# A change to a kernel

A Trainium2 kernel in Tile for eight cores. Each change is traced through the code before it is run; then its result is given, and at the end why.

## The inputs

From the reference program:

~~~python
D_MODEL = 1024
BATCH = 1
SEQ = 1024
DEPTH = 1
GRID_W = 64
HEAD_DIM = 64
NA_HEADS = 4
NA_ROWS_MAX = 8
NA_COLS = 16
SWA_Q_HEADS = 8
SWA_KV_HEADS = 2
SWA_WINDOW = 128
SWA_BLOCK = 128
POOL_WINDOWS = (2, 4, 8, 16)
POOL_GROUP_DIM = 64
D_A = NA_HEADS * HEAD_DIM
D_B = SWA_Q_HEADS * HEAD_DIM
D_BKV = SWA_KV_HEADS * HEAD_DIM
D_C = len(POOL_WINDOWS) * POOL_GROUP_DIM
D_MIX = D_A + D_B + D_C
D_IN = 3 * D_A + D_B + 2 * D_BKV + D_C
N_GROUPS = 4
EXPERTS_PER_GROUP = 8
N_EXPERTS = N_GROUPS * EXPERTS_PER_GROUP
TOP_K_INNER = 2
D_EXPERT = 256
RMS_EPS = 1e-6
kernel_name = 'hybrid_natten_swa_pool_hmoe_encoder'
_drawn_inputs = setup_float32
def setup_float32(seed: int = 0) -> dict:
    key = jax.random.key(0)
    ks = jax.random.split(key, 17)
    n = jax.random.normal
    f32 = jnp.float32
    return {
        'x': n(ks[0], (BATCH, SEQ, D_MODEL), f32),
        'norm1_g': 1.0 + 0.05 * n(ks[1], (DEPTH, D_MODEL), f32),
        'w_in': n(ks[2], (DEPTH, D_MODEL, D_IN), f32) * D_MODEL ** -0.5,
        'nat_bias': 0.2 * n(ks[3], (DEPTH, NA_HEADS, 2 * NA_ROWS_MAX - 1, 2 * NA_COLS - 1), f32),
        'swa_sink': n(ks[4], (DEPTH, SWA_Q_HEADS), f32),
        'pool_w': n(ks[5], (DEPTH, len(POOL_WINDOWS), POOL_GROUP_DIM, POOL_GROUP_DIM), f32) * POOL_GROUP_DIM ** -0.5,
        'pool_scale': 1.0 + 0.1 * n(ks[6], (DEPTH, D_C), f32),
        'w_out': n(ks[7], (DEPTH, D_MIX, D_MODEL), f32) * D_MIX ** -0.5,
        'norm2_g': 1.0 + 0.05 * n(ks[8], (DEPTH, D_MODEL), f32),
        'router_g_w': n(ks[9], (DEPTH, D_MODEL, N_GROUPS), f32) * D_MODEL ** -0.5,
        'router_g_b': 0.01 * n(ks[10], (DEPTH, N_GROUPS), f32),
        'router_e_w': n(ks[11], (DEPTH, D_MODEL, N_EXPERTS), f32) * D_MODEL ** -0.5,
        'router_e_b': 0.01 * n(ks[12], (DEPTH, N_EXPERTS), f32),
        'expert_w_gate': n(ks[13], (DEPTH, N_EXPERTS, D_MODEL, D_EXPERT), f32) * D_MODEL ** -0.5,
        'expert_w_up': n(ks[14], (DEPTH, N_EXPERTS, D_MODEL, D_EXPERT), f32) * D_MODEL ** -0.5,
        'expert_w_down': n(ks[15], (DEPTH, N_EXPERTS, D_EXPERT, D_MODEL), f32) * D_EXPERT ** -0.5,
        'final_g': 1.0 + 0.05 * n(ks[16], (D_MODEL,), f32),
    }
def setup_float32(seed=0):
    import zlib
    import numpy as np
    out = dict(_drawn_inputs(seed))
    spreads = {}
    factors = {'swa_sink': 2.83, 'router_g_b': 3.567, 'router_e_b': 5.039}
    for name, (base, spread) in spreads.items():
        noise = np.random.default_rng([zlib.crc32(name.encode()), seed]).standard_normal(out[name].shape)
        drawn = base * np.exp(spread * noise) if base else spread * noise
        out[name] = __import__('jax').numpy.asarray(drawn.astype(out[name].dtype))
    for name, factor in factors.items():
        out[name] = (out[name] * factor).astype(out[name].dtype)
    return out
def setup_inputs():
    return {k: jnp.asarray(v).astype(jnp.bfloat16) for k, v in setup_float32(0).items()}
~~~

## The kernel

This version passes the check below. Parts that the changes do not touch are left out, as marked.

~~~python
# ... lines 1 to 6 stand in the diff
ALU = mybir.AluOpType
ACT = mybir.ActivationFunctionType
AX = mybir.AxisListType
NEG = -1.0e30
C = 22
H2 = C // 2
G8 = [list(range(8))]
def input_shard_spec():
    return {}
def _bf16(a):
    import ml_dtypes
    return np.ascontiguousarray(a.astype(ml_dtypes.bfloat16))
def _tables():
    absd = np.full((8, 128, 384), 1.0e30, np.float32)
    nam = np.full((8, 2, 64, 74), NEG, np.float32)
    pa = np.zeros((8, 128, 4, 128), np.float32)
    pe = np.zeros((8, 128, 4, 128), np.float32)
    cs = np.clip(np.arange(64) - 8, 0, 48)
    for c in range(8):
        bs = min(max(c - 1, 0), 5)
        bn = min(max(c - 2, 0), 3)
# ... lines 28 to 38 left out
        for g, w in enumerate((2, 4, 8, 16)):
            for t in range(128):
                T = c * 128 + t
                lo, hi = max(T - w // 2, 0), min(T + w // 2, 1024)
                inv = 1.0 / (hi - lo)
                for s in range(lo, hi):
                    if c * 128 <= s < c * 128 + 128:
                        pa[c, s - c * 128, g, t] += inv
# ... lines 47 to 49 left out
                pa[c, t, g, t] -= 1.0
    return absd, nam.reshape(8, 128, 74), pa.reshape(8, 128, 512), np.concatenate([pe[..., 0:8], pe[..., 120:128]], axis=3).reshape(8, 128, 64)
def kernel(tc, ins, outs):
    nc = tc.nc
    V, S, P, T, Y = nc.vector, nc.scalar, nc.gpsimd, nc.tensor, nc.sync
# ... lines 55 to 58 left out
    pa_d = nc.inline_tensor(_bf16(pa_h), name="pa")
    pe_d = nc.inline_tensor(_bf16(pe_h), name="pe")
    eye = np.eye(128, dtype=np.float32)
    edge = np.concatenate([eye[:, 0:8], eye[:, 120:128]], axis=1)
    tri_d = nc.inline_tensor(_bf16(np.concatenate([np.triu(np.ones((128, 128), np.float32)), edge], axis=1)), name="tri")
    cst = np.concatenate([eye, np.tile(np.arange(1, C + 1, dtype=np.float32), (128, 1)), np.tile(np.arange(8, dtype=np.float32), (128, 1))], axis=1)
# ... lines 65 to 67 left out
    eg, eu, ed = ins["expert_w_gate"][0], ins["expert_w_up"][0], ins["expert_w_down"][0]
    with (
        tc.sbuf_pool(name="cp", bufs=1) as cp,
        tc.sbuf_pool(name="wk", bufs=2) as wk,
        tc.psum_pool(name="ps", bufs=1) as ps,
    ):
        def pA(shape, dt=F32, name="pA"):
            return ps.tile(shape, dt, name=name, tag="A", bufs=4)
        def pT(shape, dt=F32, name="pT"):
            return ps.tile(shape, dt, name=name, tag="T", bufs=2)
        def pO(shape, dt=F32, name="pO"):
            return ps.tile(shape, dt, name=name, tag="O", bufs=2)
        def sb(shape, dt, name, tag=None):
            return cp.tile(shape, dt, name=name, tag=tag or name)
# ... lines 82 to 85 left out
        def after(dma, earlier, kind=mybir.DependencyClass.Sync):
            tc.add_manual_dep(dma.ins, earlier.ins.name, mybir.DependencyInfo(kind, mybir.DependencyReason.DATA))
        with tc.manual_schedule():
            kvb = sb([128, 256], BF, "kvb")
            kva = sb([128, 512], BF, "kva_own")
            kvb_all = sb([128, 8, 256], BF, "kvb_all")
            kva_all = sb([128, 8, 512], BF, "kva_all")
            ue_all = sb([128, 256], BF, "ue_all")
            oT = sb([128, 8, 128], BF, "oT")
            with tc.collective(replica_groups=G8, shared_outs=[kvb_all[:], kva_all[:], ue_all[:]], sems=3) as cc:
                NOSYNC = mybir.DependencyClass.NoSync
                wkvb = sb([128, 8, 256], BF, "wkvb")
                wkva = sb([128, 2, 8, 256], BF, "wkva")
                wqb = sb([128, 8, 512], BF, "wqb")
                wqa = sb([128, 8, 256], BF, "wqa")
                wcu = sb([128, 8, 256], BF, "wcu")
                xo = sb([128, 1024], BF, "xo")
                cstt = sb([128, 128 + C + 8], F32, "cstt")
                idf = cstt[:, 0:128]
                iotaC = cstt[:, 128 : 128 + C]
                iota8 = cstt[:, 128 + C : 128 + C + 8]
                S.dma_start(out=cstt[:], in_=cst_d[:, :])
                grow = sb([18, 128], BF, "grow")
                S.dma_start(out=grow[0:8], in_=ins["norm1_g"][0].rearrange("(c p) -> c p", p=128))
                wload(S, wkvb, 1280, 256, 0, 4)
                warm = sb([128, 1], F32, "warm")
                V.memset(warm[:], 0.0)
                S.activation(out=warm[:], in_=warm[:], func=ACT.Exp)
                pid = Y.partition_id()
                Y.dma_start(out=xo[:], in_=x[bass.ds(pid * 128, 128), :])
                wload(Y, wkvb, 1280, 256, 4, 8)
                absd = sb([128, 384], BF, "absd")
                Y.dma_start(out=absd[:], in_=absd_d[bass.ds(pid, 1)].rearrange("o p f -> p (o f)"))
                wload(Y, wqb, 768, 512, 0, 4)
                wload(Y, wqb, 768, 512, 4, 8)
                wload(Y, wkva[:, 0], 256, 256)
                nb = sb([4, 15, 31], BF, "nb")
                S.dma_start(out=nb[:], in_=ins["nat_bias"][0])
                sink = sb([128, 8], BF, "sink")
                S.dma_start(out=sink[:], in_=bass.AP(ins["swa_sink"][0:1, :].tensor, 0, [[0, 128], [1, 8]]))
                namt = sb([128, 74], BF, "namt")
                Y.dma_start(out=namt[:], in_=nam_d[bass.ds(pid, 1)].rearrange("o p f -> p (o f)"))
                vpid = V.partition_id()
                zero = sb([128, 512], BF, "zero")
                V.memset(zero[:], 0.0)
                nhalf = sb([128, 1], F32, "nhalf")
# ... lines 132 to 141 stand in the diff
                qn = sb([128, 4, 128], BF, "qn")
                V.memset(qs[:], 0.0)
# ... lines 144 to 151 stand in the diff
                gtp1 = pT([128, 8], BF, "gtp1")
                T.transpose(gtp1[:], grow[0:8], idb[0:8, 0:8])
                g1f = sb([128, 8], F32, "g1f")
                V.tensor_copy(out=g1f[:], in_=gtp1[:])
                def rstd_of(parts, n, name):
                    m = sb([n, 1], F32, name + "m")
                    if len(parts) == 1:
                        P.tensor_scalar(out=m[:], in0=parts[0], scalar1=1e-6, scalar2=None, op0=ALU.add)
                    else:
                        P.tensor_scalar(out=m[:], in0=parts[0], scalar1=parts[1], scalar2=1e-6, op0=ALU.add, op1=ALU.add)
                    r = sb([n, 1], F32, name)
                    P.tensor_tensor(out=r[:], in0=m[:], in1=nhalf[0:n], op=ALU.pow)
                    return r
                junk = sb([128, 1024], BF, "junk")
                ss1 = sb([128, 1], F32, "ss1")
                S.activation(out=junk[:], in_=xo[:], func=ACT.Square, scale=1.0 / 32.0, accum_out=ss1[:])
                rs1 = rstd_of([ss1[:]], 128, "rs1")
                hT = sb([128, 8, 128], BF, "hT")
                xTr = sb([128, 8, 128], BF, "xTr")
                for hh in range(2):
                    xtp = pT([128, 4, 128], BF, "xtp")
                    for k in range(4):
                        T.transpose(xtp[:, k], xo[:, 512 * hh + 128 * k : 512 * hh + 128 * k + 128], idb[:])
                    V.tensor_tensor(out=hT[:, 4 * hh : 4 * hh + 4], in0=xtp[:], in1=g1f[:, 4 * hh : 4 * hh + 4].unsqueeze(2).broadcast_to([128, 4, 128]), op=ALU.mult)
                    S.copy(out=xTr[:, 4 * hh : 4 * hh + 4], in_=xtp[:])
                V.tensor_copy(out=pb[:, 3:18, 17:48], in_=nb[:, :, ::-1])
                Y.dma_start(out=scr[:, :, :], in_=pb[:])
                diag = sb([128, 128], F32, "diag")
                V.tensor_scalar(out=diag[:], in0=idf, scalar1=rs1[:], scalar2=None, op0=ALU.mult)
                kpb = pA([128, 128], name="kpb")
                for k in range(8):
                    T.matmul(kpb[:], lhsT=wkvb[:, k, 0:128], rhs=hT[:, k], start=k == 0, stop=k == 7)
                rbp = pA([128, 128], F32, "rbp")
                T.matmul(rbp[:], lhsT=onesf[:], rhs=diag[:], start=True, stop=True)
                vpb = pA([128, 128], name="vpb")
                for k in range(8):
                    T.matmul(vpb[:], lhsT=hT[:, k], rhs=wkvb[:, k, 128:256], start=k == 0, stop=k == 7)
                rb = sb([128, 128], F32, "rb")
                V.tensor_copy(out=rb[:], in_=rbp[:])
                kvb_k = V.tensor_tensor(out=kvb[:, 0:128], in0=kpb[:], in1=rb[:], op=ALU.mult)
                kvb_v = S.activation(out=kvb[:, 128:256], in_=vpb[:], func=ACT.Copy, scale=rs1[:])
                inc = cc.remote_dma_broadcast_einops(kvb_all[:], kvb[:], remote_sem=cc.sems[0], repeat="R p f -> S p R f")
                cc.wait_inc(cc.sems[0], inc, acquire=[kvb_all[:]])
                second = [wload(Y, wkva[:, 1], 512, 256), wload(Y, wqa, 0, 256)]
                btr = sb([128, 4, 640], BF, "btr")
                d0 = 9 - ((pid >= 1) + (pid >= 2) + (pid >= 6) + (pid >= 7)) * 2
                for i in range(2):
                    base = scr[0, bass.ds(d0 - i, 12), :]
                    src = bass.AP(base.tensor, base.offset + 33, [[1, 64], [21 * 64, 4], [1, 640]])
                    second.append(Y.dma_start(out=btr[64 * i : 64 * i + 64], in_=src))
# ... lines 202 to 205 left out
                P.tensor_tensor(out=nam[:], in0=namt[:, 0:64].unsqueeze(1).broadcast_to([128, 10, 64]), in1=namt[:, 64:74].unsqueeze(2).broadcast_to([128, 10, 64]), op=ALU.add)
                nsink = sb([128, 8], F32, "nsink")
                V.tensor_scalar(out=nsink[:], in0=sink[:], scalar1=-1.0, scalar2=None, op0=ALU.mult)
                bias_s = sb([128, 8, 384], BF, "bias_s")
                for h in range(8):
                    V.tensor_scalar(out=bias_s[:, h], in0=absd[:], scalar1=-(2.0 ** -(h + 1)), scalar2=None, op0=ALU.mult)
                sinkf = sb([128, 8], F32, "sinkf")
                V.tensor_copy(out=sinkf[:], in_=sink[:])
                for kvh in range(2):
                    qp = pA([128, 2, 128], name="qp")
                    for m in range(2):
                        for k in range(8):
                            mm = 2 * kvh + m
                            T.matmul(qp[:, m], lhsT=wqb[:, k, 128 * mm : 128 * mm + 128], rhs=hT[:, k], start=k == 0, stop=k == 7)
                    for half in range(2):
                        o = qs[64 * kvh : 64 * kvh + 64, 4 * kvh : 4 * kvh + 4].rearrange("p (m t) f -> p t m f", t=2)[:, half]
                        V.scalar_tensor_tensor(out=o, in0=qp[64 * half : 64 * half + 64], scalar=0.125, in1=rb[64 * half : 64 * half + 64].unsqueeze(1).broadcast_to([64, 2, 128]), op0=ALU.mult, op1=ALU.mult)
# ... lines 223 to 225 left out
                V.tensor_copy(out=ksw[:], in_=kvb_all[:, bass.ds(bs, 3)])
                evac = []
                def natten_k():
                    kpa = pO([128, 2, 128], name="kpa")
# ... lines 230 to 233 left out
                def natten_v():
                    vpa = pO([128, 256], name="vpa")
# ... lines 236 to 238 left out
                def natten_send(kpa, vpa):
                    evac.append(V.tensor_tensor(out=kva[:, 0:256].rearrange("p (a b) -> p a b", a=2), in0=kpa[:], in1=rb[:].unsqueeze(1).broadcast_to([128, 2, 128]), op=ALU.mult))
                    evac.append(S.activation(out=kva[:, 256:512], in_=vpa[:], func=ACT.Copy, scale=rs1[:]))
                    inc = cc.remote_dma_broadcast_einops(kva_all[:], kva[:], remote_sem=cc.sems[1], repeat="R p f -> S p R f")
                    cc.wait_inc(cc.sems[1], inc, acquire=[kva_all[:]])
                def natten_q():
                    qpa = pA([128, 2, 128], name="qpa")
                    for m in range(2):
                        for k in range(8):
                            T.matmul(qpa[:, m], lhsT=wqa[:, k, 128 * m : 128 * m + 128], rhs=hT[:, k], start=k == 0, stop=k == 7)
                    for half in range(2):
                        r = slice(64 * half, 64 * half + 64)
                        o = qn[r].rearrange("p (m t) f -> p t m f", t=2)[:, half]
                        V.scalar_tensor_tensor(out=o, in0=qpa[r], scalar=0.125, in1=rb[r].unsqueeze(1).broadcast_to([64, 2, 128]), op0=ALU.mult, op1=ALU.mult)
                kna = sb([128, 5, 512], BF, "kna")
                bias_n = sb([128, 4, 640], BF, "bias_n")
                def natten_bias(h):
                    P.tensor_tensor(out=bias_n[:, h].rearrange("p (a b) -> p a b", a=10), in0=btr[:, h].rearrange("p (a b) -> p a b", a=10)[:, :, ::-1], in1=nam[:], op=ALU.add)
                later = []
                def late(out_, in_):
                    later.append(Y.dma_start(out=out_, in_=in_))
                tri = sb([128, 144], BF, "tri")
                pa = sb([128, 4, 128], BF, "pa")
# ... lines 262 to 264 left out
                wo = sb([128, 8, 1024], BF, "wo")
                rb_ = sb([128, 36], BF, "rbias")
                wg = [sb([128, 8, 256], BF, f"wg{e}") for e in range(4)]
                wu = [sb([128, 8, 256], BF, f"wu{e}") for e in range(4)]
                wd = [sb([128, 2, 1024], BF, f"wd{e}") for e in range(4)]
                gf = sb([128, 1024], BF, "gf")
                def w_out_load(hh):
                    late(wo[:, 2 * hh : 2 * hh + 2], w_out[256 * hh : 256 * hh + 256].rearrange("(c p) n -> p c n", p=128))
                def loads():
                    late(tri[:], tri_d[:, :])
                    late(wcu[:], w_in[:, 1536:1792].rearrange("(c p) n -> p c n", p=128))
                    late(grow[8:16], ins["norm2_g"][0].rearrange("(c p) -> c p", p=128))
                    late(grow[16:18], ins["pool_scale"][0].rearrange("(c p) -> c p", p=128))
                    late(pa[:], pa_d[bass.ds(pid, 1)].rearrange("o p f -> p (o f)"))
# ... lines 279 to 302 left out
                g2f, pscf = gcol[:, 8:16], gcol[:, 16:18]
# ... lines 304 to 308 left out
                def pool_edges():
# ... lines 310 to 312 left out
                    inc = cc.remote_dma_broadcast_einops(ue_all[:], ue[:], remote_sem=cc.sems[2], repeat="R p f -> S (R p) f")
                    cc.wait_inc(cc.sems[2], inc, acquire=[ue_all[:]])
# ... lines 315 to 333 left out
                def softmax(parts, bias, init, cols, pout):
                    sneg = wk.tile([128, 640], F32, name="sneg", tag="sneg", bufs=3)
# ... lines 336 to 342 left out
                def scores_s(pair):
# ... lines 344 to 346 left out
                    for i in range(2):
                        sp = pA([128, 384], name="sp")
                        T.matmul(sp[:], lhsT=qs[:, 2 * pair + i], rhs=ksw[:, :, 0:128], start=True, stop=True)
                        sps.append(sp)
                    for i in range(2):
                        h = 2 * pair + i
                        softmax([sps[i][:]], bias_s[:, h], nsink[:, h : h + 1], [4 + h], pr[:, 384 * i : 384 * i + 384])
                def scores_n(h):
                    pr = wk.tile([128, 768], BF, name="pr", tag="pr", bufs=4)
                    probs[4 + h] = pr
                    kc = 128 * (h // 2)
                    spa = pA([128, 384], name="spa")
                    spb = pA([128, 256], name="spb")
                    T.matmul(spa[:], lhsT=qn[:, h], rhs=kna[:, 0:3, kc : kc + 128], start=True, stop=True)
                    T.matmul(spb[:], lhsT=qn[:, h], rhs=kna[:, 3:5, kc : kc + 128], start=True, stop=True)
                    softmax([spa[:], spb[:]], bias_n[:, h], 3.0e38, [12 + h, h], pr[:, 0:640])
                def turned(pair):
                    ptp = pT([128, 6, 128], BF, "ptp")
                    for b in range(6 if pair < 4 else 5):
                        T.transpose(ptp[:, b], probs[pair][:, 128 * b : 128 * b + 128], idb[:])
                    return ptp
                def evacuated(ptp, nblk, on_act):
                    pt = wk.tile([128, 6, 128], BF, name="pt", tag="pt", bufs=2)
                    if on_act:
                        S.copy(out=pt[:, 0:nblk], in_=ptp[:, 0:nblk])
# ... lines 372 to 374 left out
                def values_s(pair, ptp):
                    pt = evacuated(ptp, 6, False)
                    if pair == 0:
                        outp["s"] = pO([128, 8, 64], name="op_s")
# ... lines 379 to 382 left out
                def values_n(h, ptp):
                    pt = evacuated(ptp, 5, h % 2 == 0)
                    if h == 0:
                        outp["n"] = pO([128, 4, 64], name="op_n")
                    for b in range(5):
                        T.matmul(outp["n"][:, h], lhsT=pt[:, b], rhs=kna[:, b, 256 + 64 * h : 320 + 64 * h], start=b == 0, stop=b == 4)
                def normalized(o, lo, n):
                    V.reciprocal(out=rden[:, lo : lo + n], in_=den[:, lo : lo + n])
                    V.tensor_tensor(out=osb[:, 64 * lo : 64 * (lo + n)].rearrange("p (a b) -> p a b", b=64), in0=o[:], in1=rden[:, lo : lo + n].unsqueeze(2).broadcast_to([128, n, 64]), op=ALU.mult)
                def transposed_out(lo, n):
                    otp = pT([128, 4, 128], BF, "otp")
                    for m in range(n // 2):
                        T.transpose(otp[:, m], osb[:, 64 * lo + 128 * m : 64 * lo + 128 * m + 128], idb[:])
                    V.tensor_copy(out=oT[:, lo // 2 : (lo + n) // 2], in_=otp[:, 0 : n // 2])
                dl = {}
                def project(n, ks):
                    if n not in dl:
                        dl[n] = (pO, pA)[n]([128, 512], name="dl")
                    for k in ks:
                        T.matmul(dl[n][:], lhsT=oT[:, k], rhs=wo[:, k, 512 * n : 512 * n + 512], start=k == 2, stop=k == 1)
# ... lines 403 to 418 left out
                V.tensor_copy(out=kna[:, :, 0:256], in_=kva_all[:, bass.ds(bn, 5), 0:256])
                ppid = P.partition_id()
                pbn = (ppid >= 3) + (ppid >= 4) + (ppid >= 5)
                P.tensor_copy(out=kna[:, :, 256:512], in_=kva_all[:, bass.ds(pbn, 5), 256:512])
# ... lines 423 to 431 left out
                V.tensor_tensor(out=es[:], in0=nm[:, 4:12], in1=sinkf[:], op=ALU.add)
                S.activation(out=es[:], in_=es[:], func=ACT.Exp)
                t0 = turned(4)
                scores_n(2)
                V.tensor_tensor(out=den[:, 4:12], in0=den[:, 4:12], in1=es[:], op=ALU.add)
# ... lines 437 to 441 left out
                gtp = pT([128, 18], BF, "gtp")
                T.transpose(gtp[:], grow[:], idb[0:18, 0:18])
# ... lines 444 to 452 left out
                pool_out()
                transposed_out(0, 4)
                for n in range(2):
                    project(n, (6, 7, 0, 1))
            wrf = sb([128, 8, 36], F32, "wrf")
            whl = sb([128, 8, 72], BF, "whl")
            P.tensor_tensor(out=wrf[:], in0=wr[:], in1=g2f.unsqueeze(2).broadcast_to([128, 8, 36]), op=ALU.mult)
            P.tensor_copy(out=whl[:, :, 0:36], in_=wrf[:])
            P.tensor_tensor(out=whl[:, :, 36:72], in0=wrf[:], in1=whl[:, :, 0:36], op=ALU.subtract)
            x2 = sb([128, 1024], F32, "x2")
            dlb = sb([128, 1024], BF, "dlb")
            ss2 = sb([128, 2], F32, "ss2")
            dTt = sb([128, 8, 128], BF, "dTt")
            dtp = [pT([128, 4, 128], BF, "dtp") for _ in range(2)]
            for n in range(2):
                cols = slice(512 * n, 512 * n + 512)
                V.tensor_tensor(out=x2[:, cols], in0=dl[n][:], in1=xo[:, cols], op=ALU.add)
                S.activation(out=junk[:, 0:512], in_=x2[:, cols], func=ACT.Square, scale=1.0 / 32.0, accum_out=ss2[:, n : n + 1])
                V.tensor_copy(out=dlb[:, cols], in_=dl[n][:])
                for k in range(4):
# ... lines 473 to 478 stand in the diff
                    T.matmul(lgp[:], lhsT=xTr[:, k], rhs=whl[:, k, 36 * j : 36 * j + 36], start=(j == 0 and k == 0), stop=False)
            V.tensor_copy(out=dTt[:, 4:8], in_=dtp[1][:])
            rs2 = rstd_of([ss2[:, 0:1], ss2[:, 1:2]], 128, "rs2")
            for k in range(8):
                for j in range(2):
                    T.matmul(lgp[:], lhsT=dTt[:, k], rhs=whl[:, k, 36 * j : 36 * j + 36], start=False, stop=(j == 1 and k == 7))
            h2 = sb([128, 1024], BF, "h2")
            S.activation(out=h2[:], in_=x2[:], func=ACT.Copy, scale=rs2[:])
            lg = sb([128, 36], F32, "lg")
# ... lines 488 to 673 stand in the diff
~~~

## The check

Each version is built for the chip and then run in the instruction-level simulator with its race detector on. The run must end, and the outputs must be finite and agree with the reference within bounds. A version can fail by a data race, a semaphore race, a deadlock, NaN or inf, wrong values, a read of memory that it has not written, or a refusal by the build. The simulator fills memory that was never written with NaN and refuses most reads of bytes that still belong to an earlier tile. Tile gives a tile its slot at its first write; tiles of one tag take their slots in the order in which the code first writes them, while other ready work may be reordered; a deadlock over slots is found when the kernel is built.

## Change 1, to the kernel above

~~~diff
--- before.py
+++ after.py
@@ -1,6 +1,7 @@
 import numpy as np
 import concourse.bass as bass
 from concourse import mybir
+from concourse.libnrt import PhysicalAddress, get_dma_mask_from_physical, logical_to_physical_core_id
 F32 = mybir.dt.float32
 BF = mybir.dt.bfloat16
 U32 = mybir.dt.uint32
@@ -132,10 +133,10 @@
                 P.memset(nhalf[:], -0.5)
                 onesf = sb([128, 128], F32, "onesf")
                 P.memset(onesf[:], 1.0)
+                onesb = sb([128, 1], BF, "onesb")
+                P.memset(onesb[:], 1.0)
                 l8 = sb([128, 8], F32, "l8")
                 V.memset(l8[:], NEG)
-                wts = sb([128, 2], F32, "wts")
-                V.memset(wts[:], 1.0)
                 pb = sb([4, 21, 64], BF, "pb")
                 P.memset(pb[:], 0.0)
                 qs = sb([128, 8, 128], BF, "qs")
@@ -144,8 +145,6 @@
                 P.memset(qn[:], 0.0)
                 idb = sb([128, 128], BF, "idb")
                 V.tensor_copy(out=idb[:], in_=idf)
-                iota_u = sb([128, 8], U32, "iota_u")
-                V.tensor_copy(out=iota_u[:], in_=iota8)
                 wup = pO([128, 512], name="wup")
                 for i in range(7):
                     T.matmul(wup[:], lhsT=zero[:, 0:128], rhs=zero[:], start=True, stop=True)
@@ -473,6 +472,10 @@
                     T.transpose(dtp[n][:, k], dlb[:, 512 * n + 128 * k : 512 * n + 128 * k + 128], idb[:])
                 if n == 0:
                     S.copy(out=dTt[:, 0:4], in_=dtp[0][:])
+            def awake(n):
+                idle = pO([128, 512], name="idle")
+                for i in range(n):
+                    T.matmul(idle[:], lhsT=zero[:, 0:128], rhs=zero[:], start=True, stop=True)
             lgp = pA([128, 36], name="lgp")
             for j in range(2):
                 for k in range(8):
@@ -488,186 +491,198 @@
             V.scalar_tensor_tensor(out=l8[:, 0:4], in0=lgp[:, 0:4], scalar=rs2[:], in1=rb_[:, 0:4], op0=ALU.mult, op1=ALU.add)
             V.scalar_tensor_tensor(out=lg[:, 4:36], in0=lgp[:, 4:36], scalar=rs2[:], in1=rb_[:, 4:36], op0=ALU.mult, op1=ALU.add)
             gm = sb([128, 8], F32, "gm")
-            gi = sb([128, 8], U32, "gi")
-            V.max_with_indices(out_max=gm[:], out_indices=gi[:], in_=l8[:])
-            ohg = sb([128, 4], F32, "ohg")
-            V.tensor_tensor(out=ohg[:], in0=iota_u[:, 0:4], in1=gi[:, 0:1].broadcast_to([128, 4]), op=ALU.is_equal)
-            ohgb = ohg[:].unsqueeze(2).broadcast_to([128, 4, 8])
-            lsel = sb([128, 4, 8], F32, "lsel")
-            V.tensor_tensor(out=lsel[:], in0=lg[:, 4:36].rearrange("p (a b) -> p a b", a=4), in1=ohgb, op=ALU.mult)
-            es8 = sb([128, 8], F32, "es8")
-            V.tensor_reduce(out=es8[:], in_=lsel[:].rearrange("p a b -> p b a"), axis=AX.X, op=ALU.add)
+            V.max(out=gm[:], in_=l8[:])
+            pen = sb([128, 4], F32, "pen")
+            V.tensor_scalar(out=pen[:], in0=l8[:, 0:4], scalar1=gm[:, 0:1], scalar2=NEG, op0=ALU.is_lt, op1=ALU.mult)
+            lm = sb([128, 32], F32, "lm")
+            V.tensor_tensor(out=lm[:].rearrange("p (a b) -> p a b", a=4), in0=lg[:, 4:36].rearrange("p (a b) -> p a b", a=4), in1=pen[:].unsqueeze(2).broadcast_to([128, 4, 8]), op=ALU.add)
             em = sb([128, 8], F32, "em")
-            ei = sb([128, 8], U32, "ei")
-            V.max_with_indices(out_max=em[:], out_indices=ei[:], in_=es8[:])
-            oh8 = sb([128, 2, 8], F32, "oh8")
-            V.tensor_tensor(out=oh8[:], in0=iota_u[:].unsqueeze(1).broadcast_to([128, 2, 8]), in1=ei[:, 0:2].unsqueeze(2).broadcast_to([128, 2, 8]), op=ALU.is_equal)
-            m8 = sb([128, 8], F32, "m8")
-            V.tensor_tensor(out=m8[:], in0=oh8[:, 0], in1=oh8[:, 1], op=ALU.add)
+            V.max(out=em[:], in_=lm[:])
             Mb = sb([128, 32], BF, "Mb")
-            V.tensor_tensor(out=Mb[:].rearrange("p (a b) -> p a b", a=4), in0=ohgb, in1=m8[:].unsqueeze(1).broadcast_to([128, 4, 8]), op=ALU.mult)
+            V.tensor_scalar(out=Mb[:], in0=lm[:], scalar1=em[:, 1:2], scalar2=None, op0=ALU.is_ge)
+            awake(5)
             posp = pT([128, 32], name="posp")
             T.matmul(posp[:], lhsT=tri[:, 0:128], rhs=Mb[:], start=True, stop=True)
+            novp = pT([1, 32], name="novp")
+            T.matmul(novp[:], lhsT=onesb[:], rhs=Mb[:], start=True, stop=True)
             pos = sb([128, 32], F32, "pos")
             V.tensor_tensor(out=pos[:], in0=posp[:], in1=Mb[:], op=ALU.mult)
+            ngm = sb([128, 1], F32, "ngm")
+            S.mul(ngm[:], gm[:, 0:1], -1.0)
+            nem = sb([128, 1], F32, "nem")
+            S.mul(nem[:], em[:, 0:1], -1.0)
+            gex = sb([128, 4], F32, "gex")
+            gsum = sb([128, 1], F32, "gsum")
+            S.activation(out=gex[:], in_=l8[:, 0:4], func=ACT.Exp, bias=ngm[:], accum_out=gsum[:])
+            eex = sb([128, 32], F32, "eex")
+            S.activation(out=eex[:], in_=lm[:], func=ACT.Exp, bias=nem[:])
             D = sb([128, 32, C], BF, "D")
-            for hh in range(2):
+            def onehot(j):
                 V.tensor_tensor(
-                    out=D[:, 16 * hh : 16 * hh + 16], in0=pos[:, 16 * hh : 16 * hh + 16].unsqueeze(2).broadcast_to([128, 16, C]),
-                    in1=iotaC.unsqueeze(1).broadcast_to([128, 16, C]), op=ALU.is_equal,
+                    out=D[:, 8 * j : 8 * j + 8], in0=pos[:, 8 * j : 8 * j + 8].unsqueeze(2).broadcast_to([128, 8, C]),
+                    in1=iotaC.unsqueeze(1).broadcast_to([128, 8, C]), op=ALU.is_equal,
                 )
             xr_all = sb([128, 4, 8, 8, C], BF, "xr_all", "wkva")
-            xg_v = sb([128, 2, 8, 8, C], BF, "xg_v", "kva_all")
-            xg_s = sb([128, 2, 8, 8, C], BF, "xg_s", "bias_s")
+            xg_a = sb([128, 2, 8, 8, C], BF, "xg_a", "kva_all")
+            xg_b = sb([128, 2, 8, 8, C], BF, "xg_b", "bias_s")
             xr = [xr_all[:, j] for j in range(4)]
-            xg = [(xg_v, xg_s)[j % 2][:, j // 2] for j in range(4)]
+            xg = [(xg_a, xg_b)[j // 2][:, j % 2] for j in range(4)]
+            onehot(0)
+            onehot(1)
             with tc.collective(replica_groups=G8, shared_outs=[xr_all[:]], sems=4) as cc:
-                for jj in range(2):
+                incs = []
+                for j in range(4):
                     for k in range(8):
+                        gp = pA([128, 8, C], name="gp")
+                        T.matmul(gp[:], lhsT=h2[:, 128 * k : 128 * k + 128], rhs=D[:, 8 * j : 8 * j + 8], start=True, stop=True)
+                        if k % 2:
+                            S.activation(out=xg[j][:, :, k], in_=gp[:], func=ACT.Copy, scale=g2f[:, k : k + 1])
+                        else:
+                            V.tensor_scalar(out=xg[j][:, :, k], in0=gp[:], scalar1=g2f[:, k : k + 1], scalar2=None, op0=ALU.mult)
+                    incs.append(cc.remote_dma_broadcast_einops(
+                        xr[j].rearrange("p s k c -> p s (k c)"), xg[j].rearrange("p s k c -> p s (k c)"),
+                        remote_sem=cc.sems[j], rearrange="R p S f -> S p R f",
+                    ))
+                    if j < 2:
+                        onehot(j + 2)
+                    if j == 0:
+                        novf = sb([1, 1], F32, "novf")
+                        V.tensor_reduce(out=novf[:], in_=novp[:], axis=AX.X, op=ALU.max)
+                        nov = sb([1, 1], U32, "nov")
+                        V.tensor_copy(out=nov[:], in_=novf[:])
+                for j in range(4):
+                    cc.wait_inc(cc.sems[j], incs[j], acquire=[xr[j]])
+            ew = sb([128, 32], F32, "ew")
+            esum = sb([128, 1], F32, "esum")
+            V.tensor_tensor_reduce(out=ew[:], in0=eex[:], in1=Mb[:], scale=1.0, scalar=0.0, op0=ALU.mult, op1=ALU.add, accum_out=esum[:])
+            wden = sb([128, 1], F32, "wden")
+            V.tensor_tensor(out=wden[:], in0=esum[:], in1=gsum[:], op=ALU.mult)
+            V.reciprocal(out=wden[:], in_=wden[:])
+            W32 = sb([128, 32], F32, "W32")
+            V.tensor_scalar(out=W32[:], in0=ew[:], scalar1=wden[:], scalar2=None, op0=ALU.mult)
+            novr = nc.values_load(nov[:], min_val=0, max_val=128)
+            fb = sb([128, 8192], BF, "fb", "wo")
+            with tc.If(novr > C):
+                wov = sb([128, 32], F32, "wov")
+                V.tensor_scalar(out=wov[:], in0=pos[:], scalar1=C + 0.5, scalar2=None, op0=ALU.is_ge)
+                V.tensor_tensor(out=wov[:], in0=wov[:], in1=W32[:], op=ALU.mult)
+                fw = [fb[:, 2048 * i : 2048 * i + 2048] for i in range(3)]
+                fh = fb[:, 6144:7168].rearrange("p (a b) -> p a b", a=8)
+                fact = fb[:, 7168:7424]
+                fat = fb[:, 7424:7680].rearrange("p (a b) -> p a b", a=2)
+                ftp = pT([128, 8, 128], BF, "ftp")
+                for k in range(8):
+                    T.transpose(ftp[:, k], h2[:, 128 * k : 128 * k + 128], idb[:])
+                V.tensor_tensor(out=fh, in0=ftp[:], in1=g2f.unsqueeze(2).broadcast_to([128, 8, 128]), op=ALU.mult)
+                with tc.For_i(0, 32, 1) as e:
+                    for i, w in enumerate((eg, eu, ed)):
+                        Y.dma_start(out=fw[i].rearrange("p (a b) -> p a b", a=(8, 8, 2)[i]), in_=w[bass.ds(e, 1)].rearrange("o (c p) n -> p (o c) n", p=128))
+                    fgu = [pA([128, 256], name="fgu") for _ in range(2)]
+                    for i in range(2):
+                        wt = fw[i].rearrange("p (a b) -> p a b", a=8)
+                        for k in range(8):
+                            T.matmul(fgu[i][:], lhsT=fh[:, k], rhs=wt[:, k], start=k == 0, stop=k == 7)
+                    fsg = wk.tile([128, 256], F32, name="fsg", tag="sneg", bufs=3)
+                    S.activation(out=fsg[:], in_=fgu[0][:], func=ACT.Silu)
+                    V.tensor_tensor(out=fact, in0=fsg[:], in1=fgu[1][:], op=ALU.mult)
+                    fap = pT([128, 2, 128], BF, "fap")
+                    for i in range(2):
+                        T.transpose(fap[:, i], fact[:, 128 * i : 128 * i + 128], idb[:])
+                    V.tensor_copy(out=fat, in_=fap[:])
+                    fwc = wk.tile([128, 1], F32, name="fwc", tag="fwc")
+                    V.tensor_copy(out=fwc[:], in_=wov[:, bass.ds(e, 1)])
+                    wt = fw[2].rearrange("p (a b) -> p a b", a=2)
+                    for n in range(2):
+                        fy = pO([128, 512], name="fy")
+                        xn = x2[:, 512 * n : 512 * n + 512]
                         for i in range(2):
-                            j = 2 * jj + i
-                            gp = (pA, pT)[i]([128, 8, C], name="gp")
-                            T.matmul(gp[:], lhsT=h2[:, 128 * k : 128 * k + 128], rhs=D[:, 8 * j : 8 * j + 8], start=True, stop=True)
-                            if i == 0:
-                                V.tensor_scalar(out=xg[j][:, :, k], in0=gp[:], scalar1=g2f[:, k : k + 1], scalar2=None, op0=ALU.mult)
+                            T.matmul(fy[:], lhsT=fat[:, i], rhs=wt[:, i, 512 * n : 512 * n + 512], start=i == 0, stop=i == 1)
+                        V.scalar_tensor_tensor(out=xn, in0=fy[:], scalar=fwc[:], in1=xn, op0=ALU.mult, op1=ALU.add)
+            DW = sb([128, 4, 2, 8, H2], BF, "DW")
+            for j in range(4):
+                V.tensor_tensor(
+                    out=DW[:, j].rearrange("p h s a -> p s h a"), in0=D[:, 8 * j : 8 * j + 8].rearrange("p s (h a) -> p s h a", h=2),
+                    in1=W32[:, 8 * j : 8 * j + 8].unsqueeze(2).unsqueeze(3).broadcast_to([128, 8, 2, H2]),
+                    op=ALU.mult,
+                )
+            WT = sb([8 * H2, 8, 128], BF, "WT")
+            wtp = pT([8 * H2, 8, 128], BF, "wtp")
+            for j in range(4):
+                for hh in range(2):
+                    T.transpose(wtp[:, 2 * j + hh], DW[:, j, hh], idb[:])
+            V.tensor_copy(out=WT[:], in_=wtp[:])
+            x2h = sb([128, 2, 1024], BF, "x2h", "kna")
+            P.tensor_copy(out=x2h[:, 0], in_=x2[:])
+            P.tensor_tensor(out=x2h[:, 1], in0=x2[:], in1=x2h[:, 0], op=ALU.subtract)
+            M = 8 * H2
+            yr = [sb([M, 2, 1024], BF, f"yr{j}", ("wqa", "wkvb", "wcu", "kvb_all")[j]) for j in range(4)]
+            ys = [sb([M, 2, 1024], BF, f"ys{j}", ("wqb", "ys1")[j % 2]) for j in range(4)]
+            hx = {}
+            def gate_up(j):
+                gps = pA([128, 2, 2, 8, H2], name="gps")[:]
+                ups = pA([128, 2, 2, 8, H2], name="ups")[:]
+                for ps_, w in ((gps, wg[j]), (ups, wu[j])):
+                    for m in range(2):
+                        for k in range(8):
+                            T.matmul(ps_[:, m], lhsT=w[:, k, 128 * m : 128 * m + 128], rhs=xr[j][:, :, k].rearrange("p s (h a) -> p h s a", h=2), start=k == 0, stop=k == 7)
+                sg = wk.tile([128, 2, 2, 8, H2], F32, name="sg", tag="sneg", bufs=3)
+                S.activation(out=sg[:], in_=gps, func=ACT.Silu)
+                hx[j] = wk.tile([128, 2, 2, 8, H2], BF, name="hx", tag="hx")
+                fl = "p m h s c -> p (m h s c)"
+                V.tensor_tensor(out=hx[j][:].rearrange(fl), in0=sg[:].rearrange(fl), in1=ups.rearrange(fl), op=ALU.mult)
+            with tc.collective(replica_groups=G8, shared_outs=[y[:] for y in yr], sems=4) as cc:
+                def down(j):
+                    for hh in range(2):
+                        for n in range(2):
+                            yp = (pT, pO)[n]([M, 512], name="yp")
+                            for m in range(2):
+                                T.matmul(yp[:], lhsT=hx[j][:, m, hh], rhs=wd[j][:, m, 512 * n : 512 * n + 512], start=m == 0, stop=m == 1)
+                            if n == 0:
+                                V.tensor_copy(out=ys[j][:, hh, 0:512], in_=yp[:])
                             else:
-                                S.activation(out=xg[j][:, :, k], in_=gp[:], func=ACT.Copy, scale=g2f[:, k : k + 1])
-                    for j in (2 * jj, 2 * jj + 1):
-                        inc = cc.remote_dma_broadcast_einops(
-                            xr[j].rearrange("p s k c -> p s (k c)"), xg[j].rearrange("p s k c -> p s (k c)"),
-                            remote_sem=cc.sems[j], rearrange="R p S f -> S p R f",
-                        )
-                        cc.wait_inc(cc.sems[j], inc, acquire=[xr[j]])
-        ngm = sb([128, 1], F32, "ngm")
-        V.tensor_scalar(out=ngm[:], in0=gm[:, 0:1], scalar1=-1.0, scalar2=None, op0=ALU.mult)
-        gex = sb([128, 4], F32, "gex")
-        gsum = sb([128, 1], F32, "gsum")
-        S.activation(out=gex[:], in_=l8[:, 0:4], func=ACT.Exp, bias=ngm[:], accum_out=gsum[:])
-        S.activation(out=wts[:, 1:2], in_=em[:, 0:1], func=ACT.Exp, scale=-1.0, bias=em[:, 1:2])
-        wden = sb([128, 1], F32, "wden")
-        V.tensor_scalar(out=wden[:], in0=wts[:, 1:2], scalar1=1.0, scalar2=gsum[:], op0=ALU.add, op1=ALU.mult)
-        V.reciprocal(out=wden[:], in_=wden[:])
-        V.tensor_scalar(out=wts[:], in0=wts[:], scalar1=wden[:], scalar2=None, op0=ALU.mult)
-        w8 = sb([128, 8], F32, "w8")
-        V.tensor_scalar(out=w8[:], in0=oh8[:, 0], scalar1=wts[:, 0:1], scalar2=None, op0=ALU.mult)
-        V.scalar_tensor_tensor(out=w8[:], in0=oh8[:, 1], scalar=wts[:, 1:2], in1=w8[:], op0=ALU.mult, op1=ALU.add)
-        W32 = sb([128, 32], F32, "W32")
-        V.tensor_tensor(out=W32[:].rearrange("p (a b) -> p a b", a=4), in0=ohgb, in1=w8[:].unsqueeze(1).broadcast_to([128, 4, 8]), op=ALU.mult)
-        wov = sb([128, 32], F32, "wov")
-        V.tensor_scalar(out=wov[:], in0=pos[:], scalar1=C + 0.5, scalar2=None, op0=ALU.is_ge)
-        novp = pT([1, 32], name="novp")
-        T.matmul(novp[:], lhsT=onesf[:, 0:1], rhs=wov[:], start=True, stop=True)
-        novf = sb([1, 1], F32, "novf")
-        V.tensor_reduce(out=novf[:], in_=novp[:], axis=AX.X, op=ALU.add)
-        nov = sb([1, 1], U32, "nov")
-        V.tensor_copy(out=nov[:], in_=novf[:])
-        V.tensor_tensor(out=wov[:], in0=wov[:], in1=W32[:], op=ALU.mult)
-        novr = nc.values_load(nov[:], min_val=0, max_val=256)
-        fb = sb([128, 8192], BF, "fb", "wo")
-        with tc.If(novr > 0):
-            fw = [fb[:, 2048 * i : 2048 * i + 2048] for i in range(3)]
-            fh = fb[:, 6144:7168].rearrange("p (a b) -> p a b", a=8)
-            fact = fb[:, 7168:7424]
-            fat = fb[:, 7424:7680].rearrange("p (a b) -> p a b", a=2)
-            ftp = pT([128, 8, 128], BF, "ftp")
-            for k in range(8):
-                T.transpose(ftp[:, k], h2[:, 128 * k : 128 * k + 128], idb[:])
-            V.tensor_tensor(out=fh, in0=ftp[:], in1=g2f.unsqueeze(2).broadcast_to([128, 8, 128]), op=ALU.mult)
-            with tc.For_i(0, 32, 1) as e:
-                for i, w in enumerate((eg, eu, ed)):
-                    Y.dma_start(out=fw[i].rearrange("p (a b) -> p a b", a=(8, 8, 2)[i]), in_=w[bass.ds(e, 1)].rearrange("o (c p) n -> p (o c) n", p=128))
-                fgu = [pA([128, 256], name="fgu") for _ in range(2)]
+                                S.copy(out=ys[j][:, hh, 512:1024], in_=yp[:])
+                    return cc.remote_dma_broadcast_einops(yr[j][:], ys[j][:], remote_sem=cc.sems[j], rearrange="R (S a) h f -> S (R a) h f")
+                incs = []
+                for j in range(5):
+                    if j < 4:
+                        gate_up(j)
+                    if j > 0:
+                        incs.append(down(j - 1))
+                for j in range(4):
+                    cc.wait_inc(cc.sems[j], incs[j], acquire=[yr[j][:]])
+            mo = [pA([128, 512], name="mo") for _ in range(2)]
+            for n in range(2):
+                cols = slice(512 * n, 512 * n + 512)
                 for i in range(2):
-                    wt = fw[i].rearrange("p (a b) -> p a b", a=8)
-                    for k in range(8):
-                        T.matmul(fgu[i][:], lhsT=fh[:, k], rhs=wt[:, k], start=k == 0, stop=k == 7)
-                fsg = wk.tile([128, 256], F32, name="fsg", tag="sneg", bufs=3)
-                S.activation(out=fsg[:], in_=fgu[0][:], func=ACT.Silu)
-                V.tensor_tensor(out=fact, in0=fsg[:], in1=fgu[1][:], op=ALU.mult)
-                fap = pT([128, 2, 128], BF, "fap")
-                for i in range(2):
-                    T.transpose(fap[:, i], fact[:, 128 * i : 128 * i + 128], idb[:])
-                V.tensor_copy(out=fat, in_=fap[:])
-                fwc = wk.tile([128, 1], F32, name="fwc", tag="fwc")
-                V.tensor_copy(out=fwc[:], in_=wov[:, bass.ds(e, 1)])
-                wt = fw[2].rearrange("p (a b) -> p a b", a=2)
+                    T.matmul(mo[n][:], lhsT=idb[:], rhs=x2h[:, i, cols], start=i == 0, stop=False)
+            for j in range(4):
                 for n in range(2):
-                    fy = pO([128, 512], name="fy")
-                    xn = x2[:, 512 * n : 512 * n + 512]
-                    for i in range(2):
-                        T.matmul(fy[:], lhsT=fat[:, i], rhs=wt[:, i, 512 * n : 512 * n + 512], start=i == 0, stop=i == 1)
-                    V.scalar_tensor_tensor(out=xn, in0=fy[:], scalar=fwc[:], in1=xn, op0=ALU.mult, op1=ALU.add)
-        DW = sb([128, 4, 2, 8, H2], BF, "DW")
-        for j in range(4):
-            V.tensor_tensor(
-                out=DW[:, j].rearrange("p h s a -> p s h a"), in0=D[:, 8 * j : 8 * j + 8].rearrange("p s (h a) -> p s h a", h=2),
-                in1=W32[:, 8 * j : 8 * j + 8].unsqueeze(2).unsqueeze(3).broadcast_to([128, 8, 2, H2]),
-                op=ALU.mult,
-            )
-        WT = sb([8 * H2, 8, 128], BF, "WT")
-        wtp = pT([8 * H2, 8, 128], BF, "wtp")
-        for j in range(4):
-            for hh in range(2):
-                T.transpose(wtp[:, 2 * j + hh], DW[:, j, hh], idb[:])
-        V.tensor_copy(out=WT[:], in_=wtp[:])
-        M = 8 * H2
-        yr = [sb([M, 2, 1024], BF, f"yr{j}", ("wqa", "wkvb", "wcu", "kvb_all")[j]) for j in range(4)]
-        ys = [sb([M, 2, 1024], BF, f"ys{j}", ("wqb", "ys1")[j % 2]) for j in range(4)]
-        hx = {}
-        def gate_up(j):
-            gps = pA([128, 2, 2, 8, H2], name="gps")[:]
-            ups = pA([128, 2, 2, 8, H2], name="ups")[:]
-            for ps_, w in ((gps, wg[j]), (ups, wu[j])):
-                for m in range(2):
-                    for k in range(8):
-                        T.matmul(ps_[:, m], lhsT=w[:, k, 128 * m : 128 * m + 128], rhs=xr[j][:, :, k].rearrange("p s (h a) -> p h s a", h=2), start=k == 0, stop=k == 7)
-            sg = wk.tile([128, 2, 2, 8, H2], F32, name="sg", tag="sneg", bufs=3)
-            S.activation(out=sg[:], in_=gps, func=ACT.Silu)
-            hx[j] = wk.tile([128, 2, 2, 8, H2], BF, name="hx", tag="hx")
-            fl = "p m h s c -> p (m h s c)"
-            V.tensor_tensor(out=hx[j][:].rearrange(fl), in0=sg[:].rearrange(fl), in1=ups.rearrange(fl), op=ALU.mult)
-        with tc.collective(replica_groups=G8, shared_outs=[y[:] for y in yr], sems=4) as cc:
-            def down(j):
-                for hh in range(2):
-                    for n in range(2):
-                        yp = (pT, pO)[n]([M, 512], name="yp")
-                        for m in range(2):
-                            T.matmul(yp[:], lhsT=hx[j][:, m, hh], rhs=wd[j][:, m, 512 * n : 512 * n + 512], start=m == 0, stop=m == 1)
-                        if n == 0:
-                            V.tensor_copy(out=ys[j][:, hh, 0:512], in_=yp[:])
-                        else:
-                            S.copy(out=ys[j][:, hh, 512:1024], in_=yp[:])
-                inc = cc.remote_dma_broadcast_einops(yr[j][:], ys[j][:], remote_sem=cc.sems[j], rearrange="R (S a) h f -> S (R a) h f")
-                cc.wait_inc(cc.sems[j], inc, acquire=[yr[j][:]])
-            for j in range(5):
-                if j < 4:
-                    gate_up(j)
-                if j > 0:
-                    down(j - 1)
-        x2h = sb([128, 2, 1024], BF, "x2h", "kna")
-        P.tensor_copy(out=x2h[:, 0], in_=x2[:])
-        P.tensor_tensor(out=x2h[:, 1], in0=x2[:], in1=x2h[:, 0], op=ALU.subtract)
-        mo = [pA([128, 512], name="mo") for _ in range(2)]
-        for n in range(2):
-            cols = slice(512 * n, 512 * n + 512)
-            for i in range(2):
-                T.matmul(mo[n][:], lhsT=idb[:], rhs=x2h[:, i, cols], start=i == 0, stop=False)
-        for j in range(4):
+                    for hh in range(2):
+                        T.matmul(mo[n][:], lhsT=WT[:, 2 * j + hh], rhs=yr[j][:, hh, 512 * n : 512 * n + 512], start=False, stop=(j == 3 and hh == 1))
+            ss3 = sb([128, 2], F32, "ss3")
+            x3 = sb([128, 1024], F32, "x3", "bias_n")
             for n in range(2):
-                for hh in range(2):
-                    T.matmul(mo[n][:], lhsT=WT[:, 2 * j + hh], rhs=yr[j][:, hh, 512 * n : 512 * n + 512], start=False, stop=(j == 3 and hh == 1))
-        ss3 = sb([128, 2], F32, "ss3")
-        x3 = sb([128, 1024], F32, "x3", "bias_n")
-        for n in range(2):
-            S.activation(out=junk[:, 0:512], in_=mo[n][:], func=ACT.Square, scale=1.0 / 32.0, accum_out=ss3[:, n : n + 1])
-        for n in range(2):
-            V.tensor_tensor(out=x3[:, 512 * n : 512 * n + 512], in0=mo[n][:], in1=gf[:, 512 * n : 512 * n + 512], op=ALU.mult)
-        rs3 = rstd_of([ss3[:, 0:1], ss3[:, 1:2]], 128, "rs3")
-        of = sb([128, 1024], BF, "of", "bias_s")
-        V.tensor_scalar(out=of[:, 0:512], in0=x3[:, 0:512], scalar1=rs3[:], scalar2=None, op0=ALU.mult)
-        S.activation(out=of[:, 512:1024], in_=x3[:, 512:1024], func=ACT.Copy, scale=rs3[:])
-        fin = sb([128, 8, 1024], BF, "fin", "wo")
-        with tc.collective(replica_groups=G8, shared_outs=[fin[:]], sems=1) as cc:
-            inc = cc.remote_dma_broadcast_einops(fin[:], of[:], remote_sem=cc.sems[0], repeat="R p f -> S p R f")
-            cc.wait_inc(cc.sems[0], inc, acquire=[fin[:]])
-        Y.dma_start(out=out.rearrange("(r p) f -> p r f", r=8), in_=fin[:])
+                S.activation(out=junk[:, 0:512], in_=mo[n][:], func=ACT.Square, scale=1.0 / 32.0, accum_out=ss3[:, n : n + 1])
+            for n in range(2):
+                V.tensor_tensor(out=x3[:, 512 * n : 512 * n + 512], in0=mo[n][:], in1=gf[:, 512 * n : 512 * n + 512], op=ALU.mult)
+            rs3 = rstd_of([ss3[:, 0:1], ss3[:, 1:2]], 128, "rs3")
+            of = sb([128, 1024], BF, "of", "bias_s")
+            V.tensor_scalar(out=of[:, 0:512], in0=x3[:, 0:512], scalar1=rs3[:], scalar2=None, op0=ALU.mult)
+            S.activation(out=of[:, 512:1024], in_=x3[:, 512:1024], func=ACT.Copy, scale=rs3[:])
+            Y.dma_start(out=out[0:128, :], in_=of[:])
+            fin = sb([128, 8, 1024], BF, "fin", "wo")
+            with tc.collective(replica_groups=G8, shared_outs=[fin[:]], sems=1) as cc:
+                for arm in tc.SwitchCoreId([mybir.EngineType.Pool], n=128):
+                    rank = arm.logical % 8
+                    top = logical_to_physical_core_id(arm.logical - rank, 0)
+                    if rank:
+                        pa_ = PhysicalAddress.from_phys(top)
+                        cc.remote_dma(fin[:, rank], of[:], remote_sem=cc.sems[0], pid=pa_.pnc, routing_id=pa_.rid, dma_engine_mask=get_dma_mask_from_physical(arm.pa.phys, top))
+                    else:
+                        cc.wait_entry_barrier(synchronizes=[fin[:, 1:8]])
+                        total = 0
+                        for r in range(1, 8):
+                            src = logical_to_physical_core_id(arm.logical + r, 0)
+                            total += bin(get_dma_mask_from_physical(src, top)).count("1")
+                        cc.wait_inc(cc.sems[0], total, acquire=[fin[:, 1:8]])
+            Y.dma_start(out=out[128:1024, :].rearrange("(r p) f -> p r f", r=7), in_=fin[:, 1:8])
~~~

### Trace

1. The diff in order.
 - Imports: three physical-address helpers are added.
 - Setup: `onesb` (BF [128,1]) is added on Pool. `wts` and `iota_u` go.
 - `awake(n)`: zero matmuls into tag O.
 - Router: `max_with_indices` becomes `V.max` plus a penalty `pen`, masked logits `lm`, and a threshold `Mb`. `novp` moves up and now counts all tokens per expert.
 - Weights: `eex`, `ew`, `esum`, `W32`.
 - Dispatch: `onehot(j)` in quarters. `gp` is tag A only. `xg_a`/`xg_b` are split by `j // 2`. All waits come after all sends.
 - `tc.If(novr > C)` with `wov` inside. Everything from here moves under `manual_schedule`.
 - `x2h` comes earlier, before the second exchange, whose waits are also deferred.
 - Final: the broadcast is replaced by a gather into rank 0 through `SwitchCoreId`. Output is written in two DMAs.

2. Names removed. `wts`, `iota_u`, `gi`, `ei`, `ohg`, `oh8`, `m8` have no printed reader left. `onesf` still has its reader at `rbp`. `iota8` is only a view. Some earlier lines are left out and cannot be searched.

3. Does the group selection stay right? `l8[:, 4:8]` keeps NEG from `V.memset(l8[:], NEG)`, so `gm[:,0]` is the maximum of the four group logits, copied exactly in F32. `is_lt` gives 0 for the winner and 1 for the others; times NEG that is 0 or -1e30. `lm` is then the logit unchanged for the eight experts of the winner, and about -1e30 elsewhere. `V.max` over 32 elements yields eight values; `em[:,1]` is the second of the winning group. `Mb = lm >= em[:,1:2]` marks two experts unless F32 logits tie exactly. A tie would mark three, which drawn F32 logits make very unlikely.

4. Weights. `eex = exp(lm - em0)`: the best expert gives 1, the second exp(em1-em0), a masked one exp(-1e30) = 0, and nothing overflows because no argument is above 0. `esum` is 1+exp(em1-em0), `gsum` is the sum of exp(l-gm) over four. `W32 = ew/(esum*gsum)` equals the old `wts/((1+e)*gsum)` spread by one-hots. `nem` and `ngm` are [128,1] F32 written by `S.mul` before use, and Tile puts the semaphores in for same-engine reads. `ew` and `esum` are F32, so no low-precision accumulation arises. The mixed F32 and BF inputs of `tensor_tensor_reduce` are converted on load.

5. Overflow test. Old: count of entries with pos >= C+0.5, branch if above 0. New: `novp = onesb.T @ Mb`, [1,32] counts per expert, largest at most 128. Position runs up to the count, so some pos > 22 exactly when max count > 22. `novr > C` with `max_val=128` is the same condition. Both operands are BF, K=128, M=1. `novp` is in PSUM and is read by Vector, which is legal. `wov` is now built inside the If and used only there.

6. PSUM slots in written order. Tag O: `dl[0]` is last read by `V.tensor_copy(out=dlb...)` before `idle`; `idle` has no reader, so its release follows its own matmuls. Tag T: the `dtp` pair is evacuated by `S.copy` and `V.tensor_copy(out=dTt[:, 4:8]...)`, then `posp`, `novp` take the two slots. No tag T tile comes until `ftp` or `wtp`, and `novp` is read at `j == 0` by `V.tensor_reduce`, earlier. Tag A: `lgp` is read by the two `scalar_tensor_tensor`; then 32 `gp` tiles rotate over four slots, each evacuated right after its matmul. `gp` is 176 F32 = 704 bytes, one bank. Nothing waits backwards.

7. Dispatch trips. j=0: D columns 0:8 from `onehot(0)`, xg_a[:,0], sem 0; then `onehot(2)`. j=1: D 8:16, xg_a[:,1], sem 1; `onehot(3)`. j=2: xg_b[:,0], D 16:24 written two trips before. j=3: xg_b[:,1]. k even goes to Vector, k odd to Scalar, so each k column is written once. Do the later waits lose anything? Each j has its own semaphore and its own `incs[j]`, and `acquire=[xr[j]]` comes before `gate_up`. The sends of this exchange wait for none of its later `wait_inc`s on the same core, so no ring of cores forms through these.
 `xg_a` sits in `kva_all`'s slot (5632 of 8192 bytes), whose readers are the `kna` copies. `xg_b` sits in `bias_s`, whose scores are done. `of` takes `bias_s` after the sends of `xg_b`.

8. The gate and down loop under program order: gu0; gu1, down0; gu2, down1; gu3, down2; down3. `hx` has two bufs: hx2 needs hx0, last read by down0, issued earlier. `ys2` takes `wqb` from `ys0`, which must await the local read of send 0. The removed position of `wait_inc` acquired `yr` only and never covered that read, so moving it takes no protection from `ys`. `yp` alternates T and O with a copy behind each. `mo` takes two A slots after the last `gps`/`ups`.

9. `x2h` is written after the If, which is where `x2` is last modified, so the fallback's sum is included. Its slot `kna` was last read by `values_n`. The subtraction on Pool reads the same partitions the copy wrote, each core reading its own 16.

10. Final gather. Rank r in 1..7 sends `of` to `fin[:, r]` of `top`, the logical id minus rank. Rank 0 waits the sum over r of popcounts of `get_dma_mask_from_physical(src, top)`; each sender uses the same function with its own physical id as source and the same `top`. The Trainium skill's DMA page states that each participating engine posts its own +1, so popcounts match if every masked engine takes part. `of` is 128 partitions, divisible by 16. Slot readiness at rank 0: the previous occupant `wo`/`fb` is finished there.

11. What do ranks 1..7 store? They run `out[0:128]` with their own `of`, and `out[128:1024]` from a `fin` nobody wrote on that core. There the bytes are old `wo` weights: finite, not NaN. So their local `out` is wrong. Whether this matters turns on whose `out` is compared, and whether the simulator counts those bytes as another tile's; `shared_outs=[fin[:]]` declares the tile on every core. On rank 0 both DMAs are complete: rows 0:128 from `of`, rows 128r from `fin[:, r]`, disjoint DRAM. `fin[:,0]` is not read.

12. If, For_i and SwitchCoreId now stand inside `manual_schedule`; the printed lines show no rule against it. The small added tiles are hundreds of bytes against removed ones.

13. Weighing: routing, weights, slots and semaphores all close. The riskiest new access is the read of `fin[:, 1:8]`; on rank 0 `cc.wait_inc(cc.sems[0], total, acquire=[fin[:, 1:8]])` closes it. On the other ranks it stays open, as a stale read or wrong values, harmless if rank 0 holds the result, which the gather's design implies. The forecast is a pass, with the stale `fin` read as the main risk.

Verdict before the run: it passes the check (chance of passing: 69 in 100).

### Result

The version read memory that it had not written, or went out of bounds.

~~~text
concourse.bass_interp.WorkerFailure: Worker process crashed during simulation: 2 (exit code 1), 3 (exit code 1), 4 (exit code 1), 5 (exit code 1), 6 (exit code 1), 8 (exit code 1)
Worker 2 raised RuntimeError: Attempt to read data for sbuf tensor fin_1265 (id: 167) accessed memory that's potentially conflicting with
- wo_295 (line 82, id: 56)
(The other workers' errors are in this exception's `raised`, and on stderr.)
~~~

## Trying a fix

Step 11 left this open. Every rank runs the `Y.dma_start` that reads `fin[:, 1:8]`, but only rank 0 receives those slices; elsewhere `fin_1265` still overlaps `wo_295`. The load from `fin` can therefore be moved into rank 0's arm, behind that arm's `cc.wait_inc`.

~~~diff
--- before.py
+++ after.py
@@ -686,3 +686,3 @@
                             total += bin(get_dma_mask_from_physical(src, top)).count("1")
                         cc.wait_inc(cc.sems[0], total, acquire=[fin[:, 1:8]])
-            Y.dma_start(out=out[128:1024, :].rearrange("(r p) f -> p r f", r=7), in_=fin[:, 1:8])
+                        P.dma_start(out=out[128:1024, :].rearrange("(r p) f -> p r f", r=7), in_=fin[:, 1:8])
~~~

Ranks 1 to 7 no longer read `fin`. On rank 0 the DMA follows `cc.wait_inc` in the same arm and waits for that arm's `total`. It is issued from Pool because `SwitchCoreId` lists only that engine. New risks are a local DMA inside a switch arm and a check that compares rows 128 to 1023 on the other ranks. The gather into rank 0 suggests that it does not, so a pass is likelier. Chance of passing: 76 in 100.

The patched version passed the check.

The run confirms that the refused read was the only failure of the check; it was simulated, not run on a chip. The patch cures the fault: ranks 1 to 7 no longer store bytes that they never received, and the gather into rank 0 stays. Rows 128 to 1023 of their `out` are now left unwritten, which the check evidently accepts. The load of `fin` moves from the Sync queue to Pool's. The printed code shows no second place to mend.

## Why change 1 failed

The rule, from the stated check, is that most reads of bytes that still belong to an earlier tile are refused, this DMA's among them, on whichever core they run and whether or not their result is used. Before the change the broadcast with `repeat="R p f -> S p R f"` filled all eight columns of `fin` on every core, and `acquire=[fin[:]]` made the store wait for them. On a chip, nothing printed makes such a read fault: the peers would store stale bytes, while rank 0's `out` is complete. So only the checker objects, if rank 0's output is the one used.

The trace in hindsight. Step 11 had the fault in hand, then made the matter depend on two questions. Whose `out` is compared was the wrong one: the check refuses the read itself, whatever the comparison. "Whether the simulator counts those bytes as another tile's" was the right one, and it was left open although the stated check answers it. The step also offered `shared_outs=[fin[:]]` as a possible excuse, though a declaration writes nothing. Step 13 repeated this with "harmless if rank 0 holds the result". The tag in `sb([128, 8, 1024], BF, "fin", "wo")`, the arm split by `if rank:` and the final DMA outside any arm showed the failure before the run.

Step 10 closed the slot's reuse with "is finished there"; that concerns rank 0 only. Its premise that each popcount equals the increments was assumed from the matching helper calls; the patched version, whose store waits for `total`, passed with it.

To carry over. When a broadcast to all cores becomes a gather into one, check each later read of the destination on the cores that no longer receive anything: an unconditional DMA read of a reused slot whose bytes still belong to an earlier tile fails there, even if its result is discarded.
